# Re-laying the mLSTM gate-row buffers and folded gate weights around the key stack, and trimming a Vector-engine wait after the conv loop

A Trainium2 kernel in raw Bass, reviewed for correctness before it was run.

## The reference

~~~python
import math
import jax, jax.numpy as jnp
from jax import lax
import numpy as np
D_MODEL = 1024
BATCH = 1
SEQ = 512
DEPTH = 2
DEC_BATCH = 8
DEC_SEQ = 8
PAST_LEN = 4096
PAGE_SIZE = 128
N_MIXERS = 2
N_LAYERS_A = (DEPTH + 1) // 2
N_LAYERS_B = DEPTH // 2
PLE_DIM = 256
CONV_W = 4
D_RNN = 1536
N_BLOCKS_A = 6
BLOCK_A = D_RNN // N_BLOCKS_A
LRU_C = 8.0
INNER_M = 2 * D_MODEL
N_HEADS_M = 4
HEAD_DIM_M = INNER_M // N_HEADS_M
QKV_BLOCK = 4
N_QKV_BLOCKS = INNER_M // QKV_BLOCK
CHUNK_M = 64
D_FF = ((8 * D_MODEL + 3 * 256 - 1) // (3 * 256)) * 256
EPS = 1e-6
kernel_name = "hybrid_rglru_mlstm_decoder_step"
def rms_norm(x, g):
    xf = x.astype(jnp.float32)
    y = xf * lax.rsqrt(jnp.mean(xf * xf, axis=-1, keepdims=True) + EPS)
    return y.astype(x.dtype) * g
def causal_conv(x, buf, w, b):
    L = x.shape[1]
    xcat = jnp.concatenate([buf.astype(x.dtype), x], axis=1)
    y = b + sum(w[j] * xcat[:, j:j + L] for j in range(CONV_W))
    return y, xcat[:, L:]
def block_diag(x, w):
    nb, bi, bo = w.shape
    xs = x.reshape(*x.shape[:-1], nb, bi)
    return jnp.einsum('...ni,nio->...no', xs, w).reshape(*x.shape[:-1], nb * bo)
def _linear_combine(left, right):
    a_l, u_l = left
    a_r, u_r = right
    return a_l * a_r, a_r * u_l + u_r
def rglru_mixer(x, conv_buf, h0, w_in, conv_w, conv_b, w_r, b_r, w_i, b_i, lam, w_out):
    gate_branch, xb = jnp.split(x @ w_in, 2, axis=-1)
    xc, new_buf = causal_conv(xb, conv_buf, conv_w, conv_b)
    r = jax.nn.sigmoid((block_diag(xc, w_r) + b_r).astype(jnp.float32))
    ig = jax.nn.sigmoid((block_diag(xc, w_i) + b_i).astype(jnp.float32))
    log_a = -LRU_C * r * jax.nn.softplus(-lam.astype(jnp.float32))
    a = jnp.exp(log_a)
    u = jnp.sqrt(-jnp.expm1(2.0 * log_a)) * (ig * xc.astype(jnp.float32))
    u = u.at[:, 0].add(a[:, 0] * h0.astype(jnp.float32))
    _, h = lax.associative_scan(_linear_combine, (a, u), axis=1)
    y = (h.astype(x.dtype) * jax.nn.gelu(gate_branch)) @ w_out
    return y, new_buf, h[:, -1].astype(x.dtype)
def mlstm_chunkwise(q, k, v, log_i, log_f, C0, n0, m0):
    B, H, L, _ = q.shape
    c = CHUNK_M if L % CHUNK_M == 0 else L
    nc = L // c
    def to_chunks(t):
        return jnp.moveaxis(t.reshape(B, H, nc, c, *t.shape[3:]), 2, 0)
    causal = jnp.tril(jnp.ones((c, c), dtype=bool))
    def step(carry, xs):
        C, n, m = carry
        qc, kc, vc, li, lf = xs
        b = jnp.cumsum(lf, axis=-1)
        g = b + m[..., None]
        Dm = b[..., :, None] - b[..., None, :] + li[..., None, :]
        Dm = jnp.where(causal, Dm, -jnp.inf)
        m_t = jnp.maximum(g, jnp.max(Dm, axis=-1))
        inter = jnp.exp(g - m_t)
        S = jnp.einsum('bhtd,bhsd->bhts', qc, kc) * jnp.exp(Dm - m_t[..., None])
        num = inter[..., None] * jnp.einsum('bhtk,bhkv->bhtv', qc, C) + jnp.einsum('bhts,bhsv->bhtv', S, vc)
        den = inter * jnp.einsum('bhtk,bhk->bht', qc, n) + jnp.sum(S, axis=-1)
        h = num / jnp.maximum(jnp.abs(den), jnp.exp(-m_t))[..., None]
        b_last = b[..., -1]
        dec = b_last[..., None] - b + li
        m_new = jnp.maximum(b_last + m, jnp.max(dec, axis=-1))
        w_s = jnp.exp(dec - m_new[..., None])
        scale = jnp.exp(b_last + m - m_new)
        kw = kc * w_s[..., None]
        C_new = scale[..., None, None] * C + jnp.einsum('bhsk,bhsv->bhkv', kw, vc)
        n_new = scale[..., None] * n + jnp.sum(kw, axis=2)
        return (C_new, n_new, m_new), h
    init = (C0.astype(jnp.float32), n0.astype(jnp.float32), m0.astype(jnp.float32))
    (C, n, m), hs = lax.scan(step, init, (to_chunks(q), to_chunks(k), to_chunks(v), to_chunks(log_i), to_chunks(log_f)))
    h = jnp.moveaxis(hs, 0, 2).reshape(B, H, L, hs.shape[-1])
    return h, C, n, m
def mlstm_mixer(x, conv_buf, C0, n0, m0, w_in, conv_w, conv_b, w_q, w_k, w_v, w_gates, b_gates, norm_g, w_out):
    B, L, _ = x.shape
    xm, o_pre = jnp.split(x @ w_in, 2, axis=-1)
    xc, new_buf = causal_conv(xm, conv_buf, conv_w, conv_b)
    xc = jax.nn.silu(xc)
    q = block_diag(xc, w_q)
    k = block_diag(xc, w_k) * (HEAD_DIM_M ** -0.5)
    v = block_diag(xm, w_v)
    gates = (jnp.concatenate([q, k, v], axis=-1) @ w_gates + b_gates).astype(jnp.float32)
    log_i = jnp.moveaxis(gates[..., :N_HEADS_M], 1, 2)
    log_f = jnp.moveaxis(jax.nn.log_sigmoid(gates[..., N_HEADS_M:]), 1, 2)
    def to_heads(t):
        return t.reshape(B, L, N_HEADS_M, HEAD_DIM_M).transpose(0, 2, 1, 3).astype(jnp.float32)
    h, C, n, m = mlstm_chunkwise(to_heads(q), to_heads(k), to_heads(v), log_i, log_f, C0, n0, m0)
    h = h * lax.rsqrt(jnp.mean(h * h, axis=-1, keepdims=True) + EPS)
    h = h.transpose(0, 2, 1, 3).reshape(B, L, INNER_M).astype(x.dtype) * norm_g
    y = (jax.nn.sigmoid(o_pre) * h) @ w_out
    return y, new_buf, C.astype(x.dtype), n.astype(x.dtype), m.astype(x.dtype)
def swiglu(x, w_up, w_down):
    gate, up = jnp.split(x @ w_up, 2, axis=-1)
    return (jax.nn.silu(gate) * up) @ w_down
def trunk(x, p, rg_conv, rg_h, ml_conv, ml_C, ml_n, ml_m,
          norm_mix, norm_ffn, norm_final,
          rg_w_in, rg_conv_w, rg_conv_b, rg_w_r, rg_b_r, rg_w_i, rg_b_i, rg_lambda, rg_w_out,
          ml_w_in, ml_conv_w, ml_conv_b, ml_w_q, ml_w_k, ml_w_v, ml_w_gates, ml_b_gates, ml_norm, ml_w_out,
          ffn_w_up, ffn_w_down, ple_w_proj, ple_w_gate, ple_b_gate):
    new_rg_conv, new_rg_h = [], []
    new_ml_conv, new_ml_C, new_ml_n, new_ml_m = [], [], [], []
    for i in range(DEPTH):
        j = i // N_MIXERS
        xn = rms_norm(x, norm_mix[i])
        if i % N_MIXERS == 0:
            y, cb, hl = rglru_mixer(xn, rg_conv[j], rg_h[j], rg_w_in[j], rg_conv_w[j], rg_conv_b[j],
                                    rg_w_r[j], rg_b_r[j], rg_w_i[j], rg_b_i[j], rg_lambda[j], rg_w_out[j])
            new_rg_conv.append(cb)
            new_rg_h.append(hl)
        else:
            y, cb, Cn, nn_, mn = mlstm_mixer(xn, ml_conv[j], ml_C[j], ml_n[j], ml_m[j], ml_w_in[j], ml_conv_w[j],
                                             ml_conv_b[j], ml_w_q[j], ml_w_k[j], ml_w_v[j], ml_w_gates[j],
                                             ml_b_gates[j], ml_norm[j], ml_w_out[j])
            new_ml_conv.append(cb)
            new_ml_C.append(Cn)
            new_ml_n.append(nn_)
            new_ml_m.append(mn)
        x = x + y
        x = x + swiglu(rms_norm(x, norm_ffn[i]), ffn_w_up[i], ffn_w_down[i])
        gate = jax.nn.sigmoid(x @ ple_w_gate[i] + ple_b_gate[i])
        x = x + gate * (p[i] @ ple_w_proj[i])
    y = rms_norm(x, norm_final)
    return (y, jnp.stack(new_rg_conv), jnp.stack(new_rg_h), jnp.stack(new_ml_conv),
            jnp.stack(new_ml_C), jnp.stack(new_ml_n), jnp.stack(new_ml_m))
def setup_inputs(seed: int = 0) -> dict:
    key = jax.random.key(seed)
    keys = iter(jax.random.split(key, 48))
    def nrm(shape, scale):
        return jax.random.normal(next(keys), shape, jnp.float32) * scale
    def unif(shape, lo, hi):
        return jax.random.uniform(next(keys), shape, jnp.float32, minval=lo, maxval=hi)
    lam_a = unif((N_LAYERS_A, D_RNN), 0.9, 0.999)
    b_gates = jnp.concatenate([nrm((N_LAYERS_B, N_HEADS_M), 0.1),
                               unif((N_LAYERS_B, N_HEADS_M), 3.0, 6.0)], axis=-1)
    return {
        "x_prompt": nrm((BATCH, SEQ, D_MODEL), 1.0),
        "x_sample": nrm((DEC_BATCH, DEC_SEQ, D_MODEL), 1.0),
        "state_rglru_conv": nrm((N_LAYERS_A, DEC_BATCH, CONV_W - 1, D_RNN), 1.0),
        "state_rglru_h": nrm((N_LAYERS_A, DEC_BATCH, D_RNN), 0.5),
        "state_mlstm_conv": nrm((N_LAYERS_B, DEC_BATCH, CONV_W - 1, INNER_M), 1.0),
        "state_mlstm_C": nrm((N_LAYERS_B, DEC_BATCH, N_HEADS_M, HEAD_DIM_M, HEAD_DIM_M), 0.1),
        "state_mlstm_n": nrm((N_LAYERS_B, DEC_BATCH, N_HEADS_M, HEAD_DIM_M), 0.1),
        "state_mlstm_m": nrm((N_LAYERS_B, DEC_BATCH, N_HEADS_M), 1.0),
        "p_prompt": nrm((DEPTH, BATCH, SEQ, PLE_DIM), 1.0),
        "p_sample": nrm((DEPTH, DEC_BATCH, DEC_SEQ, PLE_DIM), 1.0),
        "norm_mix": 1.0 + nrm((DEPTH, D_MODEL), 0.01),
        "norm_ffn": 1.0 + nrm((DEPTH, D_MODEL), 0.01),
        "norm_final": 1.0 + nrm((D_MODEL,), 0.01),
        "rg_w_in": nrm((N_LAYERS_A, D_MODEL, 2 * D_RNN), D_MODEL ** -0.5),
        "rg_conv_w": nrm((N_LAYERS_A, CONV_W, D_RNN), CONV_W ** -0.5),
        "rg_conv_b": nrm((N_LAYERS_A, D_RNN), 0.01),
        "rg_w_r": nrm((N_LAYERS_A, N_BLOCKS_A, BLOCK_A, BLOCK_A), BLOCK_A ** -0.5),
        "rg_b_r": nrm((N_LAYERS_A, D_RNN), 0.01),
        "rg_w_i": nrm((N_LAYERS_A, N_BLOCKS_A, BLOCK_A, BLOCK_A), BLOCK_A ** -0.5),
        "rg_b_i": nrm((N_LAYERS_A, D_RNN), 0.01),
        "rg_lambda": jnp.log(lam_a) - jnp.log1p(-lam_a),
        "rg_w_out": nrm((N_LAYERS_A, D_RNN, D_MODEL), D_RNN ** -0.5),
        "ml_w_in": nrm((N_LAYERS_B, D_MODEL, 2 * INNER_M), D_MODEL ** -0.5),
        "ml_conv_w": nrm((N_LAYERS_B, CONV_W, INNER_M), CONV_W ** -0.5),
        "ml_conv_b": nrm((N_LAYERS_B, INNER_M), 0.01),
        "ml_w_q": nrm((N_LAYERS_B, N_QKV_BLOCKS, QKV_BLOCK, QKV_BLOCK), QKV_BLOCK ** -0.5),
        "ml_w_k": nrm((N_LAYERS_B, N_QKV_BLOCKS, QKV_BLOCK, QKV_BLOCK), QKV_BLOCK ** -0.5),
        "ml_w_v": nrm((N_LAYERS_B, N_QKV_BLOCKS, QKV_BLOCK, QKV_BLOCK), QKV_BLOCK ** -0.5),
        "ml_w_gates": nrm((N_LAYERS_B, 3 * INNER_M, 2 * N_HEADS_M), 0.1 * (3 * INNER_M) ** -0.5),
        "ml_b_gates": b_gates,
        "ml_norm": 1.0 + nrm((N_LAYERS_B, INNER_M), 0.01),
        "ml_w_out": nrm((N_LAYERS_B, INNER_M, D_MODEL), INNER_M ** -0.5),
        "ffn_w_up": nrm((DEPTH, D_MODEL, 2 * D_FF), D_MODEL ** -0.5),
        "ffn_w_down": nrm((DEPTH, D_FF, D_MODEL), D_FF ** -0.5),
        "ple_w_proj": nrm((DEPTH, PLE_DIM, D_MODEL), PLE_DIM ** -0.5),
        "ple_w_gate": nrm((DEPTH, D_MODEL, D_MODEL), D_MODEL ** -0.5),
        "ple_b_gate": nrm((DEPTH, D_MODEL), 0.01),
    }
def reference(x_prompt, x_sample, state_rglru_conv, state_rglru_h, state_mlstm_conv, state_mlstm_C,
              state_mlstm_n, state_mlstm_m, p_prompt, p_sample,
              norm_mix, norm_ffn, norm_final,
              rg_w_in, rg_conv_w, rg_conv_b, rg_w_r, rg_b_r, rg_w_i, rg_b_i, rg_lambda, rg_w_out,
              ml_w_in, ml_conv_w, ml_conv_b, ml_w_q, ml_w_k, ml_w_v, ml_w_gates, ml_b_gates, ml_norm, ml_w_out,
              ffn_w_up, ffn_w_down, ple_w_proj, ple_w_gate, ple_b_gate):
    dt = x_prompt.dtype
    Bp = x_prompt.shape[0]
    z_rg_conv = jnp.zeros((N_LAYERS_A, Bp, CONV_W - 1, D_RNN), dt)
    z_rg_h = jnp.zeros((N_LAYERS_A, Bp, D_RNN), dt)
    z_ml_conv = jnp.zeros((N_LAYERS_B, Bp, CONV_W - 1, INNER_M), dt)
    z_ml_C = jnp.zeros((N_LAYERS_B, Bp, N_HEADS_M, HEAD_DIM_M, HEAD_DIM_M), dt)
    z_ml_n = jnp.zeros((N_LAYERS_B, Bp, N_HEADS_M, HEAD_DIM_M), dt)
    z_ml_m = jnp.zeros((N_LAYERS_B, Bp, N_HEADS_M), dt)
    y_prompt, rg_conv_p, rg_h_p, ml_conv_p, ml_C_p, ml_n_p, ml_m_p = trunk(
        x_prompt, p_prompt, z_rg_conv, z_rg_h, z_ml_conv, z_ml_C, z_ml_n, z_ml_m,
        norm_mix, norm_ffn, norm_final,
        rg_w_in, rg_conv_w, rg_conv_b, rg_w_r, rg_b_r, rg_w_i, rg_b_i, rg_lambda, rg_w_out,
        ml_w_in, ml_conv_w, ml_conv_b, ml_w_q, ml_w_k, ml_w_v, ml_w_gates, ml_b_gates, ml_norm, ml_w_out,
        ffn_w_up, ffn_w_down, ple_w_proj, ple_w_gate, ple_b_gate)
    y_sample, rg_conv_s, rg_h_s, ml_conv_s, ml_C_s, ml_n_s, ml_m_s = trunk(
        x_sample, p_sample, state_rglru_conv, state_rglru_h, state_mlstm_conv, state_mlstm_C,
        state_mlstm_n, state_mlstm_m,
        norm_mix, norm_ffn, norm_final,
        rg_w_in, rg_conv_w, rg_conv_b, rg_w_r, rg_b_r, rg_w_i, rg_b_i, rg_lambda, rg_w_out,
        ml_w_in, ml_conv_w, ml_conv_b, ml_w_q, ml_w_k, ml_w_v, ml_w_gates, ml_b_gates, ml_norm, ml_w_out,
        ffn_w_up, ffn_w_down, ple_w_proj, ple_w_gate, ple_b_gate)
    return (y_prompt, y_sample,
            rg_conv_p, rg_h_p, ml_conv_p, ml_C_p, ml_n_p, ml_m_p,
            rg_conv_s, rg_h_s, ml_conv_s, ml_C_s, ml_n_s, ml_m_s)
_drawn_inputs = setup_inputs
def setup_inputs(seed=0):
    import zlib
    import numpy as np
    out = dict(_drawn_inputs(seed))
    spreads = {}
    factors = {'norm_mix': 3.552,
     'norm_ffn': 5.971,
     'norm_final': 32.756,
     'rg_b_r': 8.0,
     'rg_b_i': 8.0,
     'ml_conv_b': 15.436,
     'ml_norm': 64.0,
     'ple_b_gate': 64.0}
    for name, (base, spread) in spreads.items():
        noise = np.random.default_rng([zlib.crc32(name.encode()), seed]).standard_normal(out[name].shape)
        drawn = base * np.exp(spread * noise) if base else spread * noise
        out[name] = __import__('jax').numpy.asarray(drawn.astype(out[name].dtype))
    for name, factor in factors.items():
        out[name] = (out[name] * factor).astype(out[name].dtype)
    return out
~~~

## The kernel before

This version failed with a data race:

~~~text
RaceCondition: Single-core race (core 0)
WRITE(KW_STACK) without proper synchronization with prior op READ(LOG_F) which is DVE instruction #396, but this WRITE is only synchronized with DVE instructions through #394.
Prior Instruction I-7114 : DVE TensorScalarPtr wait:S[dve_step]>=104 out=[dt.float32@B_SUM_set:[[576, 4], [1, 576]]] in=[dt.float32@RUN_MASK_set:[[576, 4], [1, 576]], 0, dt.float32@LOG_F_set:[[576, 4], [1, 576]]] op0=AluOpType.mult reverse0=False op1=AluOpType.add reverse1=False apply_transpose=False is_tensor_scalar_addr=False is_scalar_tensor_tensor=True is_tensor_tensor_scan=True negate_second_output=False  update:S[dve_step]++1
Current Instruction I-4802 : ACT Activation wait:S[lo_rows]>=1 out=[dt.float32r@KW_STACK_set:[[1024, 128], [1, 512]]] in=[dt.float32@ps_set+2048:[[4096, 128], [1, 512]], 0, dt.float32@LO_ROWS_set:[[2, 128], [1, 1]], 0] func=ActivationFunctionType.Copy 
~~~

Parts that the change does not touch are left out, as marked.

~~~python
import itertools
from contextlib import ExitStack, contextmanager
import concourse.bass as bass
from concourse import mybir
F32 = mybir.dt.float32
F32R = mybir.dt.float32r
ALU = mybir.AluOpType
ACT = mybir.ActivationFunctionType
ds = bass.ds
P = 128
D_MODEL, SEQ, DEC_B, DEC_S = 1024, 512, 8, 8
N_STOK = DEC_B * DEC_S
GROUP_T = N_STOK // 2
T = SEQ + N_STOK
HALF_T = T // 2
HALF_TP = SEQ - HALF_T
D_RNN, INNER, D_FF, PLE = 1536, 2048, 2816, 256
CONV_W, TAIL = 4, 3
HEADS, HD = 4, 512
CX, CR, CI, CF = D_MODEL // P, D_RNN // P, INNER // P, D_FF // P
GROUPS = [(0, 8), (8, 8), (16, 6)]
EPS = 1e-6
SEG = TAIL + DEC_S
XB0 = TAIL + SEQ
WPAD = XB0 + DEC_B * SEG
WCONV = WPAD - TAIL
HSEG = 1 + DEC_S
WSCAN = SEQ + DEC_B * HSEG
NEG = -1.0e30
TOTAL = 484
RING = 4
FIRST = 1
UNITS = 8
CSLOTS = 6
HALVES = 2 * UNITS * HEADS
UNIT_BANKS = (4, 5, 6, 7)
ROWS_LOADED = 16 * 16
STATE_JOBS = 4
X_PAIRS_DONE = 6 * CX // 2
RG_N = 6
RG_SLABS = 10 * RG_N
DVE_SLABS = 4 * (RG_N - 1)
OUT_SLABS = (11, 1, 6, 6)
OUT_AHEAD = (11, 1, 6, 6)
# ... lines 45 to 68 left out
PIECES = [(h - 1 if name == "hn" else h, name, banks) for h in range(HEADS) for name, banks in head_order(h)] + [(HEADS - 1, "hn", (4,))]
BANKS = {(h, name): banks for h, name, banks in PIECES}
DONE = {(h, name): i + 1 for i, (h, name, _) in enumerate(PIECES)}
DIAG_USED = [max(DONE[h, name] for name in ("v4", "qt", "qs", "kt", "ks", "vs")) for h in range(HEADS)]
def at(h, name):
    return BANKS[h, name][0]
FREED = {(h, name, b): sum(b in banks for _, _, banks in PIECES[:i + 1])
         for i, (h, name, own) in enumerate(PIECES) for b in own}
PROBS_AT = [0, 512, 896, 1152, 1280]
TOKEN_TILES = [(i * P, min(P, T - i * P)) for i in range(-(-T // P))]
class Tally:
    looped = None
    def __init__(self, step=1):
        self.step, self.at, self.k, self.j, self.per = step, 0, 0, None, 0
    def adv(self, n=1):
        if self.j is None:
            assert Tally.looped is None, "a tally that the loop doesn't know"
            self.at += n
        else:
            self.k += n
        return self.now()
    def now(self):
        if self.j is None or not self.per:
            return (self.at + self.k) * self.step
        return self.j * (self.per * self.step) + (self.at + self.k) * self.step
def is_zero(count):
    return isinstance(count, int) and count == 0
@contextmanager
def loop(eng, n, per):
    with eng.Fori(0, n) as j:
        Tally.looped = per
        for t, p in per.items():
            t.j, t.per, t.k = j, p, 0
        yield j
        for t, p in per.items():
            assert t.k == p, (t.k, p)
            t.j, t.k, t.at = None, 0, t.at + p * n
        Tally.looped = None
def hybrid_trunk(nc, I, O):
    ctx = ExitStack()
    with ctx:
        def sb_in(stack, name, shape, dt=F32):
            return stack.enter_context(nc.sbuf_tensor(name, shape, dt))
        def sb(name, shape, dt=F32):
            return sb_in(ctx, name, shape, dt)
        credits = {}
        def sem(name, credit=0):
            s = ctx.enter_context(nc.semaphore(name))
            credits[id(s)] = credit
            return s
        waits_passed = {}
        def give_credit(eng, *sems):
            for s in sems:
                eng.nop().then_inc(s, credits[id(s)])
        def stand_alone(eng):
            if Tally.looped is not None:
                eng.sem_inc(waits_passed[id(eng)])
        X = sb("X", [P, CX, T])
        RSTD = sb("RSTD", [P, T])
        SQUARE_SUM = sb("SQUARE_SUM", [P, 2, T])
        SQUARES = sb("SQUARES", [P, 2, T])
        IDENT = sb("IDENT", [P, P])
        ONES = sb("ONES", [P, P])
        VECS1 = sb("VECS1", [P, P])
        VECS2 = sb("VECS2", [P, P])
        LAM8 = sb("LAM8", [P, 3, CR])
        EPS_COL = sb("EPS_COL", [P, 1])
        RSTD_COLS = sb("RSTD_COLS", [P, 8])
        RG_STATE_IN = sb("RG_STATE_IN", [P, CR + 2, 32])
        RG_STATE_OUT = sb("RG_STATE_OUT", [P, CR, 36])
        ML_CONV_IN = sb("ML_CONV_IN", [P, CI, 24])
        ML_CONV_OUT = sb("ML_CONV_OUT", [P, CI, 27])
        N_SAMPLES = sb("N_SAMPLES", [P, DEC_B, HEADS, 4])
        N_PROMPT = sb("N_PROMPT", [P, HEADS, 4])
        QKV_BLOCKS = sb("QKV_BLOCKS", [P, 3, CI + 4, 4])
        CAUSAL = sb("CAUSAL", [P, P])
        CAUSAL_S = sb("CAUSAL_S", [N_STOK, N_STOK])
        SEL_B = sb("SEL_B", [P, 4])
        LO_BITS = sb("LO_BITS", [P, 2, 4])
        LO_ROWS = sb("LO_ROWS", [P, 2])
        GATE_SEL = sb("GATE_SEL", [P, 36])
        BLOCK_MASK = sb("BLOCK_MASK", [P, 32])
        M_OLD = sb("M_OLD", [HEADS, DEC_B])
        GATE_BIAS = sb("GATE_BIAS", [HEADS, 2])
        M_OUT = sb("M_OUT", [HEADS, 1 + DEC_B])
        KEY_COLS = sb("KEY_COLS", [P, len(TOKEN_TILES), 8])
        KEY_WEIGHTS = sb("KEY_WEIGHTS", [P, 2, HEADS])
        def above(stack, name, kb):
            sb_in(stack, name, [P, kb * 256])
        kb36 = [P, CX, T]
        with ExitStack() as pw:
            W_RAW = sb_in(pw, "W_RAW", [P, 4, 2, 256])
            W_HI = sb_in(pw, "W_HI", [P, 4, 2, 256], F32R)
            W_LO = sb_in(pw, "W_LO", [P, 4, 2, 256], F32R)
        with ExitStack() as pc:
            C_HALVES = sb_in(pc, "C_HALVES", [P, CSLOTS, 2, HD])
        with ExitStack() as pr:
            above(pr, "weightsr", 24 + 36 + 36 + 36)
            KEY_W_STACK = sb_in(pr, "KEY_W_STACK", [HEADS, 2, P])
            rowt = lambda n: sb_in(pr, n, [HEADS, T])
            I_ROW, F_ROW, ABS_F, LOG_F, B_SUM, A_ROW, KEY_W_ROW, M_ROW, RUN_MASK, RUN_NEG = map(
                rowt, ("I_ROW", "F_ROW", "ABS_F", "LOG_F", "B_SUM", "A_ROW", "KEY_W_ROW", "M_ROW", "RUN_MASK", "RUN_NEG"))
            A_START = F_ROW
        with ExitStack() as p1:
            above(p1, "weights1", 24)
            A_HI, A_LO = sb_in(p1, "A_HI", kb36, F32R), sb_in(p1, "A_LO", kb36, F32R)
            G_HI, G_LO = sb_in(p1, "G_HI", kb36, F32R), sb_in(p1, "G_LO", kb36, F32R)
            B_HI, B_LO = sb_in(p1, "B_HI", kb36, F32R), sb_in(p1, "B_LO", kb36, F32R)
            GATE = sb_in(p1, "GATE", [P, 2, T])
            GATED = sb_in(p1, "GATED", [P, 2, T])
            P_ROWS = sb_in(p1, "P_ROWS", [P, len(TOKEN_TILES), PLE])
            Y_ROWS = sb_in(p1, "Y_ROWS", [P, 2, D_MODEL])
            RG_ROWS = sb_in(p1, "RG_ROWS", [36, D_RNN])
            ML_ROWS = sb_in(p1, "ML_ROWS", [27, INNER])
            N_ROWS = sb_in(p1, "N_ROWS", [P, 2, P])
        with ExitStack() as p0:
            above(p0, "weights0", 24 + 36)
            Y_HI, Y_LO = sb_in(p0, "Y_HI", [P, CR, T], F32R), sb_in(p0, "Y_LO", [P, CR, T], F32R)
            XB_PAD = sb_in(p0, "XB_PAD", [P, 2, WPAD + 1])
            XC_PADS = [sb_in(p0, f"XC_PAD{i}", [P, 2, WPAD + 1]) for i in range(2)]
            XC_HI, XC_LO = sb_in(p0, "XC_HI", [P, 2, T], F32R), sb_in(p0, "XC_LO", [P, 2, T], F32R)
            GELU_T = sb_in(p0, "GELU_T", [P, 2, T])
            R_GATE = sb_in(p0, "R_GATE", [P, 2, T])
            I_GATE = sb_in(p0, "I_GATE", [P, 2, T])
            TANH_T = sb_in(p0, "TANH_T", [P, 2, T])
            A_PAD = sb_in(p0, "A_PAD", [P, 2, WSCAN])
            U_PAD = sb_in(p0, "U_PAD", [P, 2, WSCAN])
            H_PAD = sb_in(p0, "H_PAD", [P, 2, WSCAN])
            Y_F32 = sb_in(p0, "Y_F32", [P, 2, T])
            A_SQUARE = sb_in(p0, "A_SQUARE", [P, 2, T])
        with ExitStack() as pl:
            above(pl, "weightsl", 24 + 36)
            X_ROWS = sb_in(pl, "X_ROWS", [P, len(TOKEN_TILES), D_MODEL])
            VEC_ROWS = sb_in(pl, "VEC_ROWS", [P, 2, P])
            N_IN_ROWS = sb_in(pl, "N_IN_ROWS", [P, P])
            RG_IN_ROWS = sb_in(pl, "RG_IN_ROWS", [32, D_RNN])
            ML_IN_ROWS = sb_in(pl, "ML_IN_ROWS", [24, INNER])
        with ExitStack() as pj:
            above(pj, "weightsj", 24 + 36)
            P_PROJ = sb_in(pj, "P_PROJ", [P, CX, T])
            P_HI, P_LO = sb_in(pj, "P_HI", [P, 2, T], F32R), sb_in(pj, "P_LO", [P, 2, T], F32R)
        with ExitStack() as pf:
            above(pf, "weightsf", 24 + 72)
            X_GAIN = sb_in(pf, "X_GAIN", [P, CX, T])
        with ExitStack() as p2:
            above(p2, "weights2", 24)
            XM_XC = sb_in(p2, "XM_XC", [P, 2 * CI, T])
            XM = XM_XC[:, 0:CI, :]
            XC = XM_XC[:, CI:2 * CI, :]
            with ExitStack() as p2a:
                above(p2a, "inputs2", 36)
                XM_PAD = sb_in(p2a, "XM_PAD", [P, 2, WPAD + 1])
                CONV_OUT = sb_in(p2a, "CONV_OUT", [P, 2, WPAD + 1])
                GATE_W = sb_in(p2a, "GATE_W", [P, 3 * CI, 4, 8])
                sb_in(p2a, "inputs_and_values", [P, 5264])
                GATE_FOLD = sb_in(p2a, "GATE_FOLD", [P, 2 * CI, 32])
            K_T = sb_in(p2, "K_T", [P, 4, T])
            Q_T = sb_in(p2, "Q_T", [P, 4, T])
            V_ROWS = sb_in(p2, "V_ROWS", [P, len(TOKEN_TILES), HD])
            V_STACK = sb_in(p2, "V_STACK", [P, 2, HD], F32R)
            V_TOKENS = sb_in(p2, "V_TOKENS", [P, 2, 4, P])
            K_WEIGHTED = sb_in(p2, "K_WEIGHTED", [P, 4, HD])
            KW_STACK = sb_in(p2, "KW_STACK", [P, 2, HD], F32R)
            PROBS = sb_in(p2, "PROBS", [P, PROBS_AT[-1]])
            C_PROMPT = sb_in(p2, "C_PROMPT", [P, 4, HD])
            QKV_DIAG = sb_in(p2, "QKV_DIAG", [P, 3, 4, P])
            K_TOKENS = sb_in(p2, "K_TOKENS", [P, 2, 4, P])
            PROBS_S = sb_in(p2, "PROBS_S", [N_STOK, N_STOK])
            EXP_ROW = sb_in(p2, "EXP_ROW", [HEADS, T])
            MAX_ROW = sb_in(p2, "MAX_ROW", [HEADS, T])
            OLD_W_ROW = sb_in(p2, "OLD_W_ROW", [HEADS, N_STOK])
            HEAD_SEL = sb_in(p2, "HEAD_SEL", [HEADS, P])
            SAMPLE_ROWS = sb_in(p2, "SAMPLE_ROWS", [P, 3, N_STOK])
            Q_OLD = sb_in(p2, "Q_OLD", [P, 4, DEC_B, 32])
            N_Q = sb_in(p2, "N_Q", [P, 4, N_STOK])
            SUMS = sb_in(p2, "SUMS", [P, T])
        NUM_ROWS = K_TOKENS[:, :, :, :].rearrange("p g c n -> p g (c n)")
        EXP_NEG_M, DEN, SCALE_F = SQUARE_SUM[:, 0, :], SQUARE_SUM[:, 1, :], SQUARES[:, 1, :]
        spare = RG_STATE_IN[:, :, :].rearrange("p c r -> p (c r)")
        rows_of = [SAMPLE_ROWS[:, :, :], spare[:, 0:3 * N_STOK].rearrange("p (k t) -> p k t", k=3)]
        KEY_SEL = spare[:, 3 * N_STOK:3 * N_STOK + 8].rearrange("p (g j) -> p g j", g=2)
        own_probs = [PROBS_S[:, :], spare[0:N_STOK, 3 * N_STOK + 8:4 * N_STOK + 8]]
        V_NEG = LO_BITS
        ROWS_KEPT = nc.dram_tensor("rows_kept", [HEADS, 2 * T + N_STOK], F32).ap()
        def old_w(h):
            return rows_of[h % 2][:, 2, :]
        ps = ctx.enter_context(nc.psum_tensor("ps", [P, 8, 512], F32))
        psv = ps[:, :, :].rearrange("p (s m h) n -> p s m h n", s=2, m=2)
        raw_loaded = [sem(f"raw_loaded{i}") for i in range(4)]
        hi_ready = sem("hi_ready")
        lo_ready = sem("lo_ready", RING)
        lo_dve = sem("lo_dve")
        slab_used = sem("slab_used", 2 * RING)
        psum_freed = [sem("psum0_freed"), sem("psum1_freed")]
        misc_done = sem("misc_done", FIRST)
        x_loaded = [sem(f"x_loaded{i}") for i in range(len(TOKEN_TILES))]
        rows_loaded = sem("rows_loaded")
        const_ready = sem("const_ready")
        act_step, dve_step, pool_step = sem("act_step"), sem("dve_step"), sem("pool_step")
        x_ready = sem("x_ready")
        xn_hi = sem("xn_hi")
        xn_ready = sem("xn_ready")
        sq_ready = sem("sq_ready")
        acc_ready = sem("acc_ready")
        acc_clear = sem("acc_clear")
        std_ready = sem("std_ready")
        lam_e = sem("lam_e")
        vecs_ready = sem("vecs_ready")
        pads_ready, conv_done, xc_hi, xc_ready = sem("pads_ready"), sem("conv_done", FIRST), sem("xc_hi", FIRST), sem("xc_ready")
        tails_out, h_out = sem("tails_out", FIRST), sem("h_out", FIRST)
        gelu_done, s_ready, a_ready = sem("gelu_done"), sem("s_ready"), sem("a_ready")
        v_in, v_ready, scan_done = sem("v_in"), sem("v_ready"), sem("scan_done", FIRST)
        y_ready, y_hi, y_lo = sem("y_ready"), sem("y_hi"), sem("y_lo", FIRST)
        silu_done = sem("silu_done")
        p_loaded, pt_hi, pt_ready = sem("p_loaded"), sem("pt_hi"), sem("pt_ready")
        out_rows, stored, y_stored = sem("out_rows"), sem("stored"), [sem("y_stored0"), sem("y_stored1")]
        wqkv_loaded, wgr_loaded, et_ready = sem("wqkv_loaded"), sem("wgr_loaded"), sem("et_ready")
        xm_copied, xc_silu = sem("xm_copied"), sem("xc_silu")
        f_ready, ln_ready, t1_ready, er_ready, iws_in = sem("f_ready"), sem("ln_ready"), sem("t1_ready"), sem("er_ready"), sem("iws_in")
        rows_ready = sem("rows_ready")
        lo_rows, gate_sel, gate_sums = sem("lo_rows"), sem("gate_sel"), sem("gate_sums")
        piece_done = sem("piece_done")
        bank_freed = [sem(f"bank{i}_freed") for i in range(8)]
        wbd_ready, sel_ready, v_stack_in, k_stack_in = sem("wbd_ready"), sem("sel_ready"), sem("v_stack_in"), sem("k_stack_in")
        q_old_ready, nq_ready, e_ready = sem("q_old_ready"), sem("nq_ready"), sem("e_ready")
        exp_done, masked = sem("exp_done"), sem("masked")
        v_stack_hi, kw_hi, k_sums = sem("v_stack_hi"), sem("kw_hi"), sem("k_sums")
        v_neg, rows_stored, rows_spread = sem("v_neg"), sem("rows_stored"), sem("rows_spread")
        squares_p, squares_s, sums_p, sums_s = sem("squares_p"), sem("squares_s"), sem("sums_p"), sem("sums_s")
        cp_stored = [sem("cp_stored0"), sem("cp_stored1")]
        c_loaded = [sem(f"c_loaded{i}") for i in range(CSLOTS)]
        c_stored = [sem(f"c_stored{i}", 16 * FIRST) for i in range(CSLOTS)]
        sd_ready, h_done = sem("sd_ready"), sem("h_done")
        states_out, xf_ready = sem("states_out"), sem("xf_ready")
        G_MIX, G_FFN, C_RCW, C_RCB, C_BR, C_BI, C_LAM = 0, 16, 32, 80, 92, 104, 116
        C_MCW, C_MCB, C_MN, C_PB, C_NF = 0, 64, 80, 96, 112
        def pair4(t):
            return t.rearrange("p m (h n) -> p (m h) n", h=2)
        def pair5(t):
            return t.rearrange("p m (h n) -> p m h n", h=2)
        def psum4(s):
            return ps[:, 4 * s:4 * s + 4, 0:HALF_T]
        RB = RSTD[:, :].rearrange("p (h n) -> p h n", h=2).unsqueeze(1).broadcast_to([P, 2, 2, HALF_T])
        def padded(t, width, seg, lead, pre):
            return (t[:, :, pre:pre + SEQ],
                    t[:, :, pre + SEQ:pre + SEQ + DEC_B * seg].rearrange("p m (b t) -> p m b t", b=DEC_B)[:, :, :, lead:lead + DEC_S])
        def tight(t):
            return t[:, :, 0:SEQ], t[:, :, SEQ:T].rearrange("p m (b t) -> p m b t", b=DEC_B)
        block = ctx.enter_context(nc.Block())
        def w_slab(w, k, col):
# ... lines 319 to 758 left out
        def _(act):
# ... lines 760 to 1014 left out
            for n in range(8):
# ... lines 1016 to 1035 left out
                act.activation(cs, CONV_OUT[:, :, XB0:XB0 + DEC_B * SEG].rearrange("p m (b t) -> p m b t", b=DEC_B)[:, :, :, 0:DEC_S],
                               ACT.Silu).then_inc(xc_silu, 1)
            def query(h, c):
                bank = BANKS[h, "qt"][c]
# ... lines 1040 to 1105 left out
            for hf in range(2):
                act.activation(SUMS[:, hf * HALF_T:hf * HALF_T + HALF_T], ps[:, 2 + hf, 0:HALF_T], ACT.Copy).then_inc(gate_sums, 1)
            link(act.activation(ABS_F[:, 0:P], IDENT[0:HEADS, :], ACT.Exp))
            act.wait_ge(f_ready, 1)
            link(act.activation(ABS_F[:, :], F_ROW[:, :], ACT.Abs))
            link(act.activation(ABS_F[:, :], ABS_F[:, :], ACT.Exp, scale=-1.0))
            act.activation(ABS_F[:, :], ABS_F[:, :], ACT.Ln, bias=1.0).then_inc(ln_ready, 1)
            sample_columns(0, "ks", K_T)
            key_stack(0)
            act.wait_ge(t1_ready, 1)
            act.activation(EXP_ROW[:, :], M_ROW[:, :], ACT.Exp, scale=-1.0)
            act.activation(OLD_W_ROW[:, :], OLD_W_ROW[:, :], ACT.Exp)
            link(act.activation(KEY_W_ROW[:, :], KEY_W_ROW[:, :], ACT.Exp))
            for g in range(2):
                ins = act.activation(
                    KEY_W_STACK[:, g, :].rearrange("p (j r t) -> p j r t", j=4, r=4)[:, :, 0:3, :],
                    KEY_W_ROW[:, SEQ + g * GROUP_T:SEQ + g * GROUP_T + GROUP_T].rearrange("p (j t) -> p j t", j=4)
                    .unsqueeze(2).broadcast_to([HEADS, 4, 3, DEC_S]), ACT.Copy)
            ins.then_inc(rows_ready, 1)
# ... lines 1125 to 1210 left out
        def _(dve):
# ... lines 1212 to 1228 left out
            def evac_padded(dst, s):
                R = RSTD[:, :]
# ... lines 1231 to 1399 left out
                u = uses[s].adv()
                if ready:
                    dve.wait_ge(psum_freed[s], u)
                    dve.nop().then_inc(x_ready, 1)
            for m in range(4):
                add_to_x(OUT_SLABS[m], m % 2, 2 * m, True)
                xn_lo(2 * m, G_FFN, A_HI, A_LO)
            rstd(1)
            dve.wait_ge(std_ready, stds.adv())
            def ffn(hi, lo):
                for g, (g0, gn) in enumerate(GROUPS):
                    with loop(dve, gn // 2, {jobs: 8, uses[0]: 1, uses[1]: 1, blk: 1, ys: 1, step: 1}) as j:
                        b = blk.adv()
                        y = ys.adv()
                        dve.wait_ge(slab_used, jobs.adv(4) + 2 * RING)
                        dve.tensor_tensor(pair5(GATE[:, :, :]), psv[:, 0, :, :, 0:HALF_T], RB, ALU.mult).then_inc(psum_freed[0], 1)
                        uses[0].adv()
                        dve.wait_ge(slab_used, jobs.adv(4) + 2 * RING)
                        dve.wait_ge(silu_done, y)
                        dve.wait_ge(y_lo, b - 1 + FIRST)
                        link(dve.tensor_tensor(pair5(GATED[:, :, :]), psv[:, 1, :, :, 0:HALF_T], pair5(GATE[:, :, :]), ALU.mult))
                        dve.nop().then_inc(psum_freed[1], 1)
                        uses[1].adv()
                        dve.tensor_tensor(pair5(GATED[:, :, :]), pair5(GATED[:, :, :]), RB, ALU.mult).then_inc(y_ready, 1)
                    ks = gn // 2
                    n = 4 if ks % 2 else 2
                    last = g == len(GROUPS) - 1
                    with loop(dve, 4 // n, {jobs: ks * n, uses[0]: n // 2, uses[1]: n // 2, hi_t: n if last else 0}) as j:
                        for m in range(n):
                            add_to_x(ks, m % 2, 4 * j + 2 * m, last)
                            if last:
                                xn_lo(4 * j + 2 * m, None, hi, lo)
            def ple(layer, P_HI, P_LO, P_PROJ, gain, hi, lo):
                dve.wait_ge(misc_done, misc.adv() + FIRST)
                dve.wait_ge(pt_hi, layer + 1)
                dve.tensor_tensor(P_LO[:, :, 0:SEQ], ps[:, 0:4:2, 0:SEQ], P_HI[:, :, 0:SEQ].bitcast(F32), ALU.subtract)
                link(dve.tensor_tensor(P_LO[:, :, SEQ:T], ps[:, 1:4:2, 0:N_STOK], P_HI[:, :, SEQ:T].bitcast(F32), ALU.subtract))
                dve.nop().then_inc(pt_ready, 1)
                dve.nop().then_inc(psum_freed[0], 1)
                uses[0].adv()
                jobs.adv(4)
                uses[0].adv(2)
                uses[1].adv(2)
                with loop(dve, 2, {jobs: 8, uses[0]: 1, uses[1]: 1, hi_t: 0 if hi is None else 2, step: 2,
                                   xf: 2 if hi is None else 0}) as j:
                    for m in range(2):
                        s = (m + 1) % 2
                        jobs.adv(4)
                        dve.wait_ge(psum_freed[s], uses[s].adv())
                        c0 = 4 * j + 2 * m
                        link(dve.tensor_tensor(GATE[:, :, :], GATE[:, :, :], P_PROJ[:, ds(c0, 2), :], ALU.mult))
                        dve.tensor_tensor(X[:, ds(c0, 2), :], X[:, ds(c0, 2), :], GATE[:, :, :], ALU.add).then_inc(x_ready, 1)
                        if hi is not None:
                            xn_lo(c0, gain, hi, lo)
                        else:
                            dve.wait_ge(x_ready, xf.adv())
                            for c in range(2):
                                ins = dve.tensor_scalar(X_GAIN[:, ds(c0 + c, 1), :], X[:, ds(c0 + c, 1), :],
                                                        VECS2[:, ds(C_NF + c + c0, 1)], None, ALU.mult)
                            ins.then_inc(xf_ready, 1)
                if hi is not None:
                    rstd(1)
                    dve.wait_ge(std_ready, stds.adv())
            ffn(A_HI, A_LO)
            ple(0, P_HI, P_LO, P_PROJ, G_MIX + 8, B_HI, B_LO)
            ml = Tally()
            link(dve.memset(XM_PAD[:, :, 0:TAIL], 0.0))
            with loop(dve, 4, {jobs: 8, uses[0]: 1, uses[1]: 1, ml: 2, step: 6}) as j:
                for m in range(2):
                    c0 = 4 * j + 2 * m
                    n = ml.adv()
                    dve.wait_ge(slab_used, jobs.adv(4) + 2 * RING)
                    dve.wait_ge(tails_out, 6 + n - 1 + FIRST)
                    dve.wait_ge(xm_copied, n - 1)
                    dve.wait_ge(conv_done, RG_N + n - 1 + FIRST)
                    evac_padded(XM_PAD, m)
                    dve.wait_ge(psum_freed[m], uses[m].adv())
                    dve.wait_ge(pads_ready, RG_N + n)
                    dve.wait_ge(xc_silu, n - 1)
                    conv(XM_PAD, CONV_OUT, c0, VECS2, C_MCW, C_MCB, CI)
            def v_stack_lo(h):
                dve.wait_ge(v_stack_hi, h + 1)
                for g, bank in enumerate(BANKS[h, "vs"]):
                    v = V_STACK[:, g, :]
                    dve.scalar_tensor_tensor(v, ps[:, bank, :], KEY_WEIGHTS[:, g, h:h + 1], v.bitcast(F32), ALU.mult, ALU.add)\
                        .then_inc(bank_freed[bank], 1)
            def k_stack_lo(h):
                dve.wait_ge(kw_hi, h + 1)
                for g, bank in enumerate(BANKS[h, "st"]):
                    k = KW_STACK[:, g, :]
                    dve.tensor_tensor(k, ps[:, bank, :], k.bitcast(F32), ALU.add).then_inc(bank_freed[bank], 1)
            def key(h, c):
                bank = BANKS[h, "kt"][c]
                dve.wait_ge(piece_done, DONE[h, "kt"])
                dve.tensor_copy(K_T[:, c, 0:SEQ], ps[:, bank, :]).then_inc(bank_freed[bank], 1)
            dve.wait_ge(xc_silu, 8)
            for c in range(4):
                bank = BANKS[0, "qt"][c]
                dve.wait_ge(piece_done, DONE[0, "qt"])
                dve.tensor_copy(Q_T[:, c, 0:SEQ], ps[:, bank, :]).then_inc(bank_freed[bank], 1)
            dve.memset(KEY_W_STACK[:, :, :], 0.0)
            link(dve.memset(RUN_MASK[:, :], 1.0))
            dve.memset(RUN_MASK[:, 0:1], 0.0)
            link(dve.memset(RUN_MASK[:, SEQ:T:DEC_S], 0.0))
            dve.tensor_scalar(RUN_NEG[:, :], RUN_MASK[:, :], 1.0, -NEG, ALU.subtract, ALU.mult)
            for hf in range(2):
                dve.wait_ge(gate_sums, 2)
                dve.nop().then_inc(bank_freed[2 + hf], 1)
            bank = at(0, "qs")
            dve.wait_ge(piece_done, DONE[0, "qs"])
            dve.tensor_copy(Q_T[:, :, SEQ:T], ps[:, bank, 0:4 * N_STOK].rearrange("p (c t) -> p c t", c=4)).then_inc(bank_freed[bank], 1)
            pg = ps[:, 2:4, 0:HALF_T]
            dve.wait_ge(wgr_loaded, 16 * 14)
            dve.wait_ge(piece_done, DONE[0, "gate_rows"])
            link(dve.tensor_copy(F_ROW[:, :].rearrange("p (h n) -> p h n", h=2), pg[32:36]))
            dve.tensor_scalar(F_ROW[:, :], F_ROW[:, :], GATE_BIAS[:, 1:2], None, ALU.add).then_inc(f_ready, 1)
            dve.tensor_scalar(I_ROW[:, :].rearrange("p (h n) -> p h n", h=2), pg[0:4], GATE_BIAS[:, 0:1], None, ALU.add).then_inc(bank_freed[2], 1)
            dve.wait_ge(bank_freed[2], FREED[0, "gate_rows", 2])
            dve.nop().then_inc(bank_freed[3], 1)
            for c in range(4):
                key(0, c)
            dve.wait_ge(ln_ready, 1)
            link(dve.scalar_tensor_tensor(LOG_F[:, :], F_ROW[:, :], 0.0, ABS_F[:, :], ALU.min, ALU.subtract))
            link(dve.tensor_tensor_scan(B_SUM[:, :], RUN_MASK[:, :], LOG_F[:, :], 0.0, ALU.mult, ALU.add))
            link(dve.tensor_tensor(A_ROW[:, :], I_ROW[:, :], B_SUM[:, :], ALU.subtract))
            link(dve.tensor_copy(A_START[:, :], A_ROW[:, :]))
            dve.tensor_scalar(A_START[:, 0:1], A_ROW[:, 0:1], 0.0, None, ALU.max)
            link(dve.tensor_tensor(A_START[:, SEQ:T:DEC_S], A_ROW[:, SEQ:T:DEC_S], M_OLD[:, :], ALU.max))
            link(dve.tensor_tensor_scan(MAX_ROW[:, :], RUN_NEG[:, :], A_START[:, :], 0.0, ALU.add, ALU.max))
            link(dve.tensor_tensor(M_ROW[:, :], B_SUM[:, :], MAX_ROW[:, :], ALU.add))
            dve.tensor_copy(M_OUT[:, 0:1], M_ROW[:, SEQ - 1:SEQ])
            dve.tensor_copy(M_OUT[:, 1:1 + DEC_B], M_ROW[:, SEQ + DEC_S - 1:T:DEC_S])
            b8 = lambda t: t.rearrange("p (b t) -> p b t", b=DEC_B)
            bc8 = lambda t: t.unsqueeze(2).broadcast_to([HEADS, DEC_B, DEC_S])
            dve.tensor_tensor(b8(OLD_W_ROW[:, :]), bc8(M_OLD[:, :]), b8(MAX_ROW[:, SEQ:T]), ALU.subtract)
            dve.tensor_scalar(KEY_W_ROW[:, 0:SEQ], A_ROW[:, 0:SEQ], MAX_ROW[:, SEQ - 1:SEQ], None, ALU.subtract)
            dve.tensor_tensor(b8(KEY_W_ROW[:, SEQ:T]), b8(A_ROW[:, SEQ:T]), bc8(MAX_ROW[:, SEQ + DEC_S - 1:T:DEC_S]),
                              ALU.subtract).then_inc(t1_ready, 1)
            dve.tensor_scalar(HEAD_SEL[:, :], ONES[0:HEADS, :], IDENT[0:HEADS, 0:1], None, ALU.mult).then_inc(sel_ready, 1)
            k_stack_lo(0)
            def square_mean(h, name, c0, t0, n):
                bank = at(h, name)
                dve.wait_ge(piece_done, DONE[h, name])
                dve.tensor_tensor(SCALE_F[:, t0:t0 + n], SCALE_F[:, t0:t0 + n], ps[:, bank, c0:c0 + n], ALU.mult).then_inc(bank_freed[bank], 1)
            def normalise(h, t0, n, rooted):
                dve.wait_ge(sd_ready, rooted)
                scale = SCALE_F[:, t0:t0 + n]
                link(dve.reciprocal(scale, scale))
                link(dve.tensor_tensor(scale, scale, DEN[:, t0:t0 + n], ALU.mult))
                for c in range(4 * h, 4 * h + 4):
                    ins = dve.scalar_tensor_tensor(XC[:, c, t0:t0 + n], XC[:, c, t0:t0 + n], VECS2[:, C_MN + c:C_MN + c + 1], scale,
                                                   ALU.mult, ALU.mult)
                ins.then_inc(h_done, 1)
            def decay_exponents(h):
                if h == 0:
                    bank = at(0, "sel0")
                    dve.wait_ge(piece_done, DONE[0, "sel0"])
                    for i in range(4):
                        ins = dve.tensor_scalar(PROBS[:, PROBS_AT[i]:PROBS_AT[i + 1]], ps[:, bank, i * P:SEQ], KEY_COLS[:, i, h:h + 1], 0.0,
                                                ALU.subtract, ALU.max)
                    ins.then_inc(bank_freed[bank], 1)
                    dve.wait_ge(bank_freed[bank], FREED[h, "sel0", bank])
                    dve.wait_ge(bank_freed[at(0, "sel2")], FREED[h, "sel2", at(0, "sel2")])
                else:
                    dve.wait_ge(rows_spread, 80 * h)
                    for i in (1, 2, 3):
                        ins = dve.tensor_scalar(PROBS[:, PROBS_AT[i]:PROBS_AT[i + 1]], PROBS[:, i * P:SEQ], KEY_COLS[:, i, h:h + 1], 0.0,
                                                ALU.subtract, ALU.max)
                    link(ins)
                    link(dve.tensor_scalar(PROBS[:, 0:SEQ], PROBS[:, 0:SEQ], KEY_COLS[:, 0, h:h + 1], 0.0, ALU.subtract, ALU.max))
                dve.tensor_scalar(own_probs[h % 2], rows_of[h % 2][0:N_STOK, 0, :], KEY_COLS[0:N_STOK, 4, h:h + 1], 0.0, ALU.subtract, ALU.max)\
                    .then_inc(e_ready, 1)
            def old_queries(h):
                bank = at(h, "qs")
                dve.wait_ge(bank_freed[bank], FREED[h, "qs", bank])
                q_old = Q_OLD[:, :, :, 0:DEC_S]
                dve.tensor_tensor(q_old, Q_T[:, :, SEQ:T].rearrange("p k (b t) -> p k b t", b=DEC_B),
                                  old_w(h).rearrange("p (b t) -> p b t", b=DEC_B).unsqueeze(1).broadcast_to([P, 4, DEC_B, DEC_S]), ALU.mult)\
                    .then_inc(q_old_ready, 1)
            def old_sums(h):
                q_old = Q_OLD[:, :, :, 0:DEC_S]
                dve.tensor_tensor(KEY_SEL[:, :, :], SEL_B[:, :].unsqueeze(1).broadcast_to([P, 2, 4]),
                                  KEY_WEIGHTS[:, :, h].unsqueeze(2).broadcast_to([P, 2, 4]), ALU.mult)
                dve.wait_ge(q_old_ready, h + 1)
                dve.tensor_tensor(N_Q[:, :, :].rearrange("p k (b t) -> p k b t", b=DEC_B), q_old,
                                  N_SAMPLES[:, :, h, :].rearrange("p b k -> p k b").unsqueeze(3).broadcast_to([P, 4, DEC_B, DEC_S]), ALU.mult)\
                    .then_inc(nq_ready, 1)
            def scores(h, name, i, c0):
                bank = at(h, name)
                dve.wait_ge(piece_done, DONE[h, name])
                p = PROBS[:, PROBS_AT[i]:PROBS_AT[i + 1]]
# ... lines 1591 to 1751 left out
        def _(pe):
# ... lines 1753 to 2072 left out
            gates(XM, CI, (12,), xm_copied)
            gates(XC, 0, (0, 4, 8), xc_silu)
            projection(0, "q")
            done(0, "gates", gates(XC, 0, (12,), xc_silu))
            sample_projection(0, "q")
            take(0, "gate_rows")
# ... lines 2079 to 2090 left out
            for i, (t0, n) in enumerate(TOKEN_TILES):
                for k, t in enumerate((A_ROW, KEY_W_ROW)):
                    pe.transpose(ps[0:n, 0, i * 8 + 4 * k:i * 8 + 4 * k + 4], t[:, t0:t0 + n], IDENT[0:4, 0:4])
            for g in range(2):
# ... lines 2095 to 2186 left out
_OUTS = [("y_prompt", (1, 512, 1024)), ("y_sample", (8, 8, 1024)),
# ... lines 2188 to 2191 left out
def kernel(**inputs):
# ... lines 2193 to 2198 left out
    for name in inputs:
        a = _np.ascontiguousarray(inputs[name])
        arrays[f"in_{name}_dram"] = a
        ins[name] = nc.dram_tensor(f"in_{name}_dram", a.shape, _mybir.dt.from_np(a.dtype), kind="ExternalInput").ap()
    for name, shape in _OUTS:
        outs[name] = nc.dram_tensor(f"out_{name}_dram", shape, _mybir.dt.float32, kind="ExternalOutput").ap()
# ... lines 2205 to 2208 left out
~~~

## The change

The change clears the bytes of `KW_STACK`, so that `key_stack(0)` can run on the Scalar engine while the Vector engine is still computing the gate rows. A `key_stack_room` gap is left in the row overlay. `KEY_W_ROW` and `M_ROW` reuse `ABS_F` and `LOG_F` once those are dead, and the remaining rows move above the gap. `GATE_FOLD` is packed directly behind `GATE_W`, and the Vector engine no longer waits for all eight SiLU steps before it evacuates the first head's queries.

~~~diff
--- before.py
+++ after.py
@@ -165,11 +165,12 @@
         with ExitStack() as pr:
             above(pr, "weightsr", 24 + 36 + 36 + 36)
             KEY_W_STACK = sb_in(pr, "KEY_W_STACK", [HEADS, 2, P])
             rowt = lambda n: sb_in(pr, n, [HEADS, T])
-            I_ROW, F_ROW, ABS_F, LOG_F, B_SUM, A_ROW, KEY_W_ROW, M_ROW, RUN_MASK, RUN_NEG = map(
-                rowt, ("I_ROW", "F_ROW", "ABS_F", "LOG_F", "B_SUM", "A_ROW", "KEY_W_ROW", "M_ROW", "RUN_MASK", "RUN_NEG"))
-            A_START = F_ROW
+            I_ROW, F_ROW, ABS_F = map(rowt, ("I_ROW", "F_ROW", "ABS_F"))
+            sb_in(pr, "key_stack_room", [P, 1088])
+            LOG_F, B_SUM, A_ROW, RUN_MASK, RUN_NEG = map(rowt, ("LOG_F", "B_SUM", "A_ROW", "RUN_MASK", "RUN_NEG"))
+            A_START, KEY_W_ROW, M_ROW = F_ROW, ABS_F, LOG_F
         with ExitStack() as p1:
             above(p1, "weights1", 24)
             A_HI, A_LO = sb_in(p1, "A_HI", kb36, F32R), sb_in(p1, "A_LO", kb36, F32R)
             G_HI, G_LO = sb_in(p1, "G_HI", kb36, F32R), sb_in(p1, "G_LO", kb36, F32R)
@@ -219,9 +220,8 @@
                 above(p2a, "inputs2", 36)
                 XM_PAD = sb_in(p2a, "XM_PAD", [P, 2, WPAD + 1])
                 CONV_OUT = sb_in(p2a, "CONV_OUT", [P, 2, WPAD + 1])
                 GATE_W = sb_in(p2a, "GATE_W", [P, 3 * CI, 4, 8])
-                sb_in(p2a, "inputs_and_values", [P, 5264])
                 GATE_FOLD = sb_in(p2a, "GATE_FOLD", [P, 2 * CI, 32])
             K_T = sb_in(p2, "K_T", [P, 4, T])
             Q_T = sb_in(p2, "Q_T", [P, 4, T])
             V_ROWS = sb_in(p2, "V_ROWS", [P, len(TOKEN_TILES), HD])
@@ -1491,9 +1491,8 @@
             def key(h, c):
                 bank = BANKS[h, "kt"][c]
                 dve.wait_ge(piece_done, DONE[h, "kt"])
                 dve.tensor_copy(K_T[:, c, 0:SEQ], ps[:, bank, :]).then_inc(bank_freed[bank], 1)
-            dve.wait_ge(xc_silu, 8)
             for c in range(4):
                 bank = BANKS[0, "qt"][c]
                 dve.wait_ge(piece_done, DONE[0, "qt"])
                 dve.tensor_copy(Q_T[:, c, 0:SEQ], ps[:, bank, :]).then_inc(bank_freed[bank], 1)
~~~

## The check

The check is the build for the chip, then a run in the instruction-level simulator with its race detector on. The run must end, and the outputs must be finite and agree with the reference within bounds. The ways it can end:

A. it passes
B. a data race: two accesses to the same memory (SBUF, PSUM or DRAM) that nothing orders, a PSUM bank conflict among them
C. a semaphore race: a wait that different increments can meet, or an increment or clear that is not ordered with a wait and can change what the wait sees
D. deadlock or hang: instructions wait on each other for ever, whether the build finds the cycle, the simulator stops, or the run times out
E. NaN or inf turns up in an output or on the way
F. wrong values: finite, but they differ from the reference by more than the check allows
G. a read of memory that was never written or still holds another tile's data, or an access out of bounds
H. the build refuses the kernel: no space, an operand or instruction that the hardware rules do not allow, or a check of the builder such as low-precision accumulation
I. the chip stops the program with an error

## The review, before the run

Byte offsets below are per partition, counted from the start of the overlays.

**The reported race.** `KW_STACK` lies at 143360–147456, and the old `LOG_F` lay at 143104–145408. Now `ABS_F` ends at 143104 and the room of 1088 floats runs to exactly 147456, where the new `LOG_F` begins. No gate row is left under `KW_STACK`, so this race is closed.

**New aliases.**
- `KEY_W_ROW = ABS_F`: the last reader of `ABS_F` is the linked `LOG_F` instruction, well before `KEY_W_ROW` is written. Safe.
- `M_ROW = LOG_F`: the scan that reads `LOG_F` is linked before `M_ROW` is written. Safe.
- `KEY_W_ROW` now lies under `K_WEIGHTED` (135168–143360). `KEY_W_STACK` and `I_ROW` already did. Weighted keys should need `KEY_COLS`, which come from the PE transposes of `KEY_W_ROW`. Safe if the hidden code does that.
- `PROBS` (147456–152576) covers `M_ROW`, `B_SUM` and the start of `A_ROW`. It is first written after `sel0`, behind `rows_ready` and the transposes. Safe.

**`GATE_FOLD`, now 150976–155072.**
- It overlaps `B_SUM`, `A_ROW` and the first 704 bytes of `RUN_MASK` (154368–156672).
- `B_SUM` and `A_ROW` are written after `ln_ready`, hence after the gate matmuls.
- `RUN_MASK` is memset early, right after the `qt` copies, while PE may still run `gates(XC, 0, (12,), xc_silu)`.
- At 128 bytes per chunk the overlap is chunks 26.5–31. With base `CI` those belong to XM.
- `gates(XM, CI, (12,), xm_copied)` precedes `projection(0, "q")`, so `piece_done` at `DONE[0, "qt"]` covers those reads. Safe, narrowly.

**The removed `dve.wait_ge(xc_silu, 8)`.** This place deserves the least trust.
- `dve.memset(KEY_W_STACK[:, :, :], 0.0)` writes 135168–136192 on four partitions. Those are the first 256 floats of `XM_PAD` chunk 0.
- The eighth `conv(XM_PAD, CONV_OUT, ...)` reads those floats on the Vector engine. `step: 6` over two calls gives three links per conv, so the reads of the last tap are covered only by `conv_done`.
- The old wait closed this: SiLU 8 on the Scalar engine comes after `conv_done` 8.
- What remains is `piece_done` for `qt`. Before that piece PE has seen `xm_copied` 8 and probably `xc_silu` 6, because chunks 12–15 of XC are gated after the projection.
- If the Scalar engine copies XM before it waits for the conv, `xm_copied` 8 proves evacuation 8 and conv 7, but not the last tap of conv 8.
- The hazard is write-after-read within one in-order engine, so values would probably survive. The kernel nevertheless synchronises such pairs elsewhere.
- One case is `dve.wait_ge(conv_done, RG_N + n - 1 + FIRST)` before each evacuation. Another is `link(ins)` before the in-place `PROBS[:, 0:SEQ]` write.
- Both suggest that the detector counts only semaphore-observed progress, even within one engine. On that rule the memset is a race.

**Other checks.**
- Scalar-engine reads of `XM_PAD` are covered by `xm_copied` 8 through PE. The conv tails start at float 512 and are not under `KEY_W_STACK`.
- The `Q_T` copies overwrite `B_HI`, which PE finished reading before `qt`.
- `F_ROW` and `ABS_F` over `CONV_OUT` come after PE's `gates` piece, which waits for SiLU 8.
- `RUN_NEG` touched `RG_ROWS` before the change as well.
- No semaphore count changes: a wait is dropped and no increment moves. There is no new deadlock, since an earlier `qt` evacuation only frees banks sooner.
- Arithmetic, shapes and dtypes are unchanged, and the overlays do not grow.

**Chances:** A 0.35, B 0.53, C 0.02, D 0.03, E 0.01, F 0.03, G 0.02, H 0.01, I 0.00.

Forecast: B.

## The result

The version failed with a data race.

~~~text
RaceCondition: Single-core race (core 0)
WRITE(KEY_W_STACK) without proper synchronization with prior op READ(XM_PAD) which is DVE instruction #376, but this WRITE is only synchronized with DVE instructions through #375.
Prior Instruction I-7057 : DVE TensorScalarPtr out=[dt.float32@CONV_OUT_set:[[1208, 128], [1, 600]]] in=[dt.float32@XM_PAD_set+3:[[1208, 128], [1, 600]], dt.float32@VECS2_set:R[DVE_tmp_7062][[128, 128], [1, 1]], dt.float32@CONV_OUT_set:[[1208, 128], [1, 600]]] op0=AluOpType.mult reverse0=False op1=AluOpType.add reverse1=False apply_transpose=False is_tensor_scalar_addr=False is_scalar_tensor_tensor=True is_tensor_tensor_scan=False negate_second_output=False 
Current Instruction I-7081 : DVE Memset out=[dt.float32@KEY_W_STACK_set:[[256, 4], [1, 256]]] mode=Const constant=0 
~~~

## The repair

A later version passed the same check. Against the failing version:

~~~diff
--- before.py
+++ after.py
@@ -1490,18 +1490,19 @@
                     dve.tensor_tensor(k, ps[:, bank, :], k.bitcast(F32), ALU.add).then_inc(bank_freed[bank], 1)
             def key(h, c):
                 bank = BANKS[h, "kt"][c]
                 dve.wait_ge(piece_done, DONE[h, "kt"])
                 dve.tensor_copy(K_T[:, c, 0:SEQ], ps[:, bank, :]).then_inc(bank_freed[bank], 1)
             for c in range(4):
                 bank = BANKS[0, "qt"][c]
                 dve.wait_ge(piece_done, DONE[0, "qt"])
                 dve.tensor_copy(Q_T[:, c, 0:SEQ], ps[:, bank, :]).then_inc(bank_freed[bank], 1)
+            dve.wait_ge(conv_done, RG_N + 8 + FIRST)
             dve.memset(KEY_W_STACK[:, :, :], 0.0)
             link(dve.memset(RUN_MASK[:, :], 1.0))
             dve.memset(RUN_MASK[:, 0:1], 0.0)
             link(dve.memset(RUN_MASK[:, SEQ:T:DEC_S], 0.0))
             dve.tensor_scalar(RUN_NEG[:, :], RUN_MASK[:, :], 1.0, -NEG, ALU.subtract, ALU.mult)
             for hf in range(2):
                 dve.wait_ge(gate_sums, 2)
                 dve.nop().then_inc(bank_freed[2 + hf], 1)
             bank = at(0, "qs")
~~~

## Why

**The fault.** Two objects share bytes, and the change removed the wait that kept their uses apart. `XM_PAD` starts after 24 KiB of weights, 72 KiB of `XM_XC` and 36 KiB of `inputs2`, which is byte 135168 counted from the start of the overlays. `KEY_W_STACK` starts after `above(pr, "weightsr", 24 + 36 + 36 + 36)`, which is 132 KiB and the same byte. `dve.memset(KEY_W_STACK[:, :, :], 0.0)` writes floats 0 to 255 on four partitions. The read in the message, `XM_PAD_set+3` with 600 elements, covers floats 3 to 602 of chunk 0 on all partitions. They share floats 3 to 255.

**Which read it is.** The earlier message puts the `B_SUM` scan at #396. Counting back over Vector instructions, without waits and nops:

- #395 is the `LOG_F` instruction, and #391 to #394 are the four `key` copies.
- #390 to #387 are the `I_ROW` write, two `F_ROW` writes and the `Q_T` sample copy.
- #386 is `RUN_NEG`, #385 to #383 are the three `RUN_MASK` memsets, and #382 is the `KEY_W_STACK` memset.
- #381 to #378 are the four `Q_T` copies.

So #376 and #377 close the last `conv(XM_PAD, CONV_OUT, ...)`, at `j` = 3 and `m` = 1. The offset of 3 fits the fourth tap. The count assumes both versions are numbered alike; the change adds or removes no Vector datapath instruction.

**Why nothing ordered them.** The loop has `step: 6` for two convs, so three links per conv fit three of the four taps. That matches "synchronized with DVE instructions through #375". The printed #376 carries no semaphore update.

Inside the loop the highest printed wait on `conv_done` is `RG_N + n - 1 + FIRST` = 6 + 8 - 1 + 1 = 14, which proves only the seventh conv. The removed `dve.wait_ge(xc_silu, 8)` had covered the eighth, because the eighth SiLU reads `CONV_OUT` after that conv. What remained, `dve.wait_ge(piece_done, DONE[0, "qt"])`, did not prove that the last tap had finished. The detector does not accept program order between these two Vector instructions as proof.

The version before the change reached #396, which is past the memset, without this report. That points at the removed wait and not at the new layout: neither `XM_PAD` nor `KEY_W_STACK` moved.

**The repair.** It is one line, `dve.wait_ge(conv_done, RG_N + 8 + FIRST)`, placed directly before the memset. The value is 15: one credit, six recurrent convs and eight mLSTM convs. It is therefore met only when the eighth conv has signalled. This is a real ordering of read before write, not a way round the check. It is narrower than the wait it replaces, because the `Q_T` copies stay ahead of it and the Scalar engine's SiLU is no longer part of the condition. Every other line of the failing version stands, so the new row layout, the aliases and the moved `GATE_FOLD` had no part in the failure, and the passing run includes them.

**Not settled.** The bodies of `conv`, of the Scalar engine's loop and of PE's `gates` are left out. That `conv_done` is raised by the last instruction of each conv, and that the eighth SiLU waits for it, is inferred. Of the Vector engine's progress that `piece_done` at `qt` carries, the message shows only that it stops short of #376.

## On a chip

Harm on a chip is unlikely: read and write are on one engine, whose queue the Trainium skill's PSUM page calls strict FIFO, and the code puts four `Q_T` copies between them. The Vector engine page measures stale data only for a read straight after a write and says that one intervening Vector instruction removes it. A write by one instruction over bytes that an earlier instruction reads is not measured there, and nothing shown ran on a chip.

## The review in hindsight

The review named the cause and chose the right letter. The deciding step was to ask what the dropped wait had protected beyond the copies beneath it. It placed `KEY_W_STACK` at 135168, found "the first 256 floats of `XM_PAD` chunk 0" there, and noted that "the reads of the last tap are covered only by `conv_done`". It then checked what the surviving `piece_done` wait could prove and found that it need not reach the last tap of conv 8.

Two questions stayed open before the run: whether the Scalar engine copies XM before it waits for the conv, and whether the detector counts program order within one engine. On the second, the review argued from `dve.wait_ge(conv_done, RG_N + n - 1 + FIRST)` and `link(ins)` that it does not, and the run bears that out for this pair of Vector instructions. Its statement about which `xc_silu` count PE had seen rests on lines left out above and was marked as probable. No real flaw shows.

## What to carry to other kernels

Before a wait is removed, list every later instruction that relied on it, on that engine or on others through its signals, not only the next one, and look for buffers that share bytes under different names. A pair on one engine counts as well: this race detector wants a wait or an explicit drain between a compute read and a later overwrite by the same engine. When the last instruction of a loop body signals a semaphore that is only waited on with "n - 1" inside the loop, the final trip is left uncovered until something after the loop waits for the full count or for a later signal that proves it, or the engine passes an explicit drain.
